# A change to a kernel

A Trainium2 kernel in raw Bass. Each change is traced through the code before it is run; then its result is given, and at the end why.

## The inputs

From the reference program:

~~~python
D_MODEL = 1024
BATCH = 1
SEQ = 512
DEPTH = 2
CHUNK = 64
D_MIX = D_MODEL
CONV_CH = D_MIX // 4
CONV_WIDTH = 31
HEAD_DIM = 64
N_Q_HEADS = (D_MIX // 2) // HEAD_DIM
N_KV_HEADS = 2
Q_PER_KV = N_Q_HEADS // N_KV_HEADS
ATTN_WIDTH = N_Q_HEADS * HEAD_DIM
KV_WIDTH = N_KV_HEADS * HEAD_DIM
WINDOW = 128
WINDOW_CHUNKS = WINDOW // CHUNK
ROPE_THETA = 500000.0
ROPE_DIM = HEAD_DIM // 4
GMLP_WIDTH = D_MIX // 4
GMLP_HEADS = 4
GMLP_HEAD_DIM = GMLP_WIDTH // GMLP_HEADS
GMLP_BLOCK = 128
OFF_CONV = 0
OFF_Q = OFF_CONV + 2 * CONV_CH
OFF_K = OFF_Q + ATTN_WIDTH
OFF_V = OFF_K + KV_WIDTH
OFF_GMLP = OFF_V + KV_WIDTH
D_IN = OFF_GMLP + 2 * GMLP_WIDTH
N_EXPERTS = 16
N_GROUPS = 4
EXPERTS_PER_GROUP = N_EXPERTS // N_GROUPS
TOP_K = 2
D_EXPERT = D_MODEL // 2
LN_EPS = 1e-5
DN_ALPHA = (2 * DEPTH) ** 0.25
DN_BETA = (8 * DEPTH) ** -0.25
kernel_name = 'hybrid_conv_swa_gmlp_moe_block'
_drawn_inputs = setup_inputs
def setup_inputs(seed: int = 0) -> dict:
    key = jax.random.key(seed)
    ks = jax.random.split(key, 24)
    f32 = jnp.float32
    def nrm(k, shape, scale):
        return jax.random.normal(k, shape, f32) * scale
    return {
        'x': nrm(ks[0], (BATCH, SEQ, D_MODEL), 1.0),
        'w_in': nrm(ks[1], (DEPTH, D_MODEL, D_IN), D_MODEL ** -0.5),
        'b_in': nrm(ks[2], (DEPTH, D_IN), 0.02),
        'conv_w': nrm(ks[3], (DEPTH, CONV_WIDTH, CONV_CH), CONV_WIDTH ** -0.5),
        'conv_b': nrm(ks[4], (DEPTH, CONV_CH), 0.02),
        'conv_ln_g': 1.0 + nrm(ks[5], (DEPTH, CONV_CH), 0.02),
        'conv_ln_b': nrm(ks[6], (DEPTH, CONV_CH), 0.02),
        'attn_sinks': nrm(ks[7], (DEPTH, N_Q_HEADS), 0.5),
        'gmlp_ln_g': 1.0 + nrm(ks[8], (DEPTH, GMLP_WIDTH), 0.02),
        'gmlp_ln_b': nrm(ks[9], (DEPTH, GMLP_WIDTH), 0.02),
        'gmlp_w_s': nrm(ks[10], (DEPTH, GMLP_HEADS, GMLP_BLOCK, GMLP_BLOCK), GMLP_BLOCK ** -0.5),
        'gmlp_b_s': 1.0 + nrm(ks[11], (DEPTH, GMLP_HEADS, GMLP_BLOCK), 0.02),
        'w_out': nrm(ks[12], (DEPTH, D_MIX, D_MODEL), (D_MIX ** -0.5) * DN_BETA),
        'b_out': nrm(ks[13], (DEPTH, D_MODEL), 0.02),
        'ln_mix_g': 1.0 + nrm(ks[14], (DEPTH, D_MODEL), 0.02),
        'ln_mix_b': nrm(ks[15], (DEPTH, D_MODEL), 0.02),
        'w_router': nrm(ks[16], (D_MODEL, N_EXPERTS), D_MODEL ** -0.5),
        'router_bias': nrm(ks[17], (N_EXPERTS,), 0.01),
        'exp_w_gate': nrm(ks[18], (DEPTH, N_EXPERTS, D_MODEL, D_EXPERT), D_MODEL ** -0.5),
        'exp_w_up': nrm(ks[19], (DEPTH, N_EXPERTS, D_MODEL, D_EXPERT), D_MODEL ** -0.5),
        'exp_w_down': nrm(ks[20], (DEPTH, N_EXPERTS, D_EXPERT, D_MODEL), (D_EXPERT ** -0.5) * DN_BETA),
        'ln_ffn_g': 1.0 + nrm(ks[21], (DEPTH, D_MODEL), 0.02),
        'ln_ffn_b': nrm(ks[22], (DEPTH, D_MODEL), 0.02),
    }
def setup_inputs(seed=0):
    import zlib
    import numpy as np
    out = dict(_drawn_inputs(seed))
    spreads = {}
    factors = {'conv_b': 3.059,
     'conv_ln_g': 4.06,
     'conv_ln_b': 5.261,
     'attn_sinks': 29.626,
     'gmlp_ln_g': 5.831,
     'gmlp_ln_b': 7.469,
     'gmlp_b_s': 5.387}
    for name, (base, spread) in spreads.items():
        noise = np.random.default_rng([zlib.crc32(name.encode()), seed]).standard_normal(out[name].shape)
        drawn = base * np.exp(spread * noise) if base else spread * noise
        out[name] = __import__('jax').numpy.asarray(drawn.astype(out[name].dtype))
    for name, factor in factors.items():
        out[name] = (out[name] * factor).astype(out[name].dtype)
    return out
~~~

## The kernel

This version passes the check below. Parts that the changes do not touch are left out, as marked.

~~~python
from contextlib import ExitStack
import numpy as np
import concourse.bass as bass
from concourse import mybir
F32 = mybir.dt.float32
BF16 = mybir.dt.bfloat16
I32 = mybir.dt.int32
F32R = mybir.dt.float32r
ALU = mybir.AluOpType
ACT = mybir.ActivationFunctionType
AX = mybir.AxisListType
P = 128
D = 1024
KD = D // P
T = 512
TT = T // P
DEPTH = 2
# ... lines 18 to 27 left out
E = 16
# ... lines 29 to 33 left out
ALPHA = (2 * DEPTH) ** 0.25
PIECE = 256
NPIECE = D_IN // PIECE
MAXCH = 64
CH = 64
# ... lines 39 to 42 left out
K_ID, K_IOTA, K_SUM, K_KG, K_TOK, K_OFF, K_LAST = 0, 128, 256, 272, 276, 284, 285
NCONST = 289
# ... lines 45 to 52 left out
def build(nc, a):
    ctx = ExitStack()
    with ctx:
# ... lines 56 to 63 left out
        slot.append([sb(f"w_{n}2", [P, 4096]) for n in ("gate", "up", "down")])
# ... lines 65 to 67 left out
        moex = sb("moex", [P, KD * T])
        xTh = shared("xTh", xT_at, KD * T, F32R)
        low_at = nc.sbuf_base
        moew = sb("moew", [P, KD * T])
        xTl = shared("xTl", low_at, KD * T, F32R)
        xtok = sb("xtok", [P, TT, D])
# ... lines 74 to 80 stand in the diff
        silu = moemem[0:64, 2048:2560]
        he = moex[:, 1792:2048]
        qr = slot[0][0][:, 0:2048].rearrange("p (m t) -> p m t", m=4)
        gv = slot[0][0][:, 2048:3072].rearrange("p (j c) -> p j c", j=TT)
        kr = slot[0][0][:, 3072:3584]
        rows3 = slot[0][0][:, 0:3072].rearrange("p (r n) -> p r n", r=3)
# ... lines 87 to 90 left out
        ycomb = [slot[1][1][:, D * j:D * j + D] for j in range(TT)]
# ... lines 92 to 108 left out
        cst = sb("cst", [P, NCONST])
        col = sb("col", [P, NCOL])
        wr = moemem[:, 2048:2048 + KD * E].rearrange("p (k e) -> p k e", k=KD)
        ident = cst[:, K_ID:K_ID + P]
# ... lines 113 to 116 left out
        small = sb("small", [P, 160])
        startf = sb("startf", [P, DEPTH, E + 1])
        starti = sb("starti", [P, DEPTH * (E + 1)], I32)
        toki = sb("toki", [P, MAXCH], I32)
        gatef = sb("gatef", [P, MAXCH])
        gather_idx = sb("gather_idx", [P, 1], I32)
        scatter_idx = sb("scatter_idx", [P, 1], I32)
        idle = sb("idle", [P, 2])
        eps = small[:, 0:1]
        mhalf = small[:, 1:5]
        bn6 = small[:, 8:20]
        mv = small[:, 20:28]
# ... lines 129 to 136 stand in the diff
        lg, ex, sel, lose, key, oh1, oh2, kk = (
            scr[:, 64 * i:64 * i + 64].rearrange("p (j e) -> p j e", j=TT) for i in range(8))
        oh12 = scr[:, 320:448].rearrange("p (r n) -> p r n", r=2)
        pr = scr[:, 512:608].rearrange("p (g m) -> p g m", m=6)
        gsc, gkey, ing = (scr[:, 608 + 16 * i:624 + 16 * i].rearrange("p (j g) -> p j g", j=TT) for i in range(3))
        r4 = [scr[:, 656 + 4 * i:660 + 4 * i] for i in range(6)]
# ... lines 143 to 163 left out
        bank = [ctx.enter_context(nc.psum_tensor(f"bank{i}", [P, 512], F32)) for i in range(8)]
        x1d = [nc.dram_tensor(f"x1_rows{l}", [T, D], F32, kind="Internal").ap() for l in range(DEPTH)]
        yd = [nc.dram_tensor(f"y_rows{l}", [T, D], F32, kind="Internal").ap() for l in range(DEPTH)]
# ... lines 167 to 205 left out
        idx_set, gathered, first_in, dst_set, scattered = (
            sem(n) for n in ("idx_set", "gathered", "first_in", "dst_set", "scattered"))
        gather_sent, scatter_sent = sem("gather_sent"), sem("scatter_sent")
        xg_moved, xg_turned, xgT_set = sem("xg_moved"), sem("xg_turned"), sem("xgT_set")
        wide_half, wide_first, wide_done, narrow_done = sem("wide_half"), sem("wide_first"), sem("wide_done"), sem("narrow_done")
        silu_set, he_set, he_turned, heT_set, y_set = (
            sem(n) for n in ("silu_set", "he_set", "he_turned", "heT_set", "y_set"))
        y_in = [sem(f"y_in{i}") for i in range(TT)]
        row_set = [sem(f"row_set{j}") for j in range(TT)]
        zero_set, y_zeroed, x1_in = sem("zero_set"), sem("y_zeroed"), sem("x1_in")
        last_set, y_added = sem("last_set"), sem("y_added")
# ... lines 217 to 225 left out
        def first_chunk(eng, l, e):
            return eng.value_load(starti[0:1, bass.ds(l * (E + 1) + e, 1)], min_val=l * E + e,
                                  max_val=(l + 1) * (MAXCH // DEPTH - 1) - (E - e))
        def turned(q, j, i):
            return bank[2 * j + i] if q % 2 else bank[4 * i + j]
        def shifted(l, ffn):
            return (0, 2) if ffn and l + 1 < DEPTH else (0, 1, 2)
# ... lines 233 to 240 left out
        def _(sp):
# ... lines 242 to 268 left out
            def load_rows(l):
                sp.wait_ge(wide_done, first_chunk(sp, l, E - 2) * 2)
                for j in range(TT):
                    sp.dma_start(ycomb[j], x1d[l][P * j:P * j + P, :]).then_inc(x1_in, 16)
            def zero_choices():
                sp.wait_ge(zero_set, 1)
                for l in range(DEPTH):
                    for j in range(TT):
                        sp.dma_start(yd[l][P * j:P * j + P, :], moemem[:, 0:D]).then_inc(y_zeroed, 16)
            for l in range(DEPTH):
                if l == 0:
# ... lines 280 to 285 left out
                    sp.sem_inc(wraw_in[0], 16)
                    sp.dma_start(col[:, :], a["cols"][l]).then_inc(col_in, 16)
                    load_piece(l, 1)
                    sp.dma_start(cst[:, :], a["const"]).then_inc(const_in, 16)
# ... lines 290 to 334 left out
                starts = [first_chunk(sp, l, e) for e in range(1, E - 1)]
# ... lines 336 to 341 left out
                if l + 1 == DEPTH:
                    load_rows(l)
            for j in range(TT):
                sp.wait_ge(row_set[j], DEPTH)
# ... lines 346 to 348 left out
        def _(pe):
# ... lines 350 to 353 left out
            def project(l):
# ... lines 355 to 430 left out
            def turn_values(l):
# ... lines 432 to 435 left out
                for j in range(TT):
                    mm = pe.transpose(bank[6][:, P * j:P * j + P], vT[:, P * j:P * j + P], ident)
                mm.then_inc(v_turned, 1)
            def turn_gates(l):
                pe.wait_ge(proj_act, l * len(PROJ_ACT) + PROJ_ACT.index(11) + 1)
                for j in range(TT):
                    for m in range(2):
                        mm = pe.transpose(bank[2 + j // 2][:, GM * (j % 2) + P * m:GM * (j % 2) + P * m + P],
                                          gvT[:, m, P * j:P * j + P], ident)
# ... lines 445 to 464 left out
            def scores(l, b):
                n = TT * l + b
                if b == 0:
                    pe.wait_ge(rot_used, 5 * (l + 1))
                    pe.wait_ge(mask_set, l + 1)
                else:
                    pe.wait_ge(p_done, n)
                for m in range(4):
                    for c in (2 * b, 2 * b + 1):
                        for g in range(2):
                            o, h = (64, 64) if c == 0 else (0, P)
                            mm = pe.matmul(bank[4 + g][64 * (c % 2):64 * (c % 2) + 64, P * m + o:P * m + P],
                                           qr[64 * g:64 * g + 64, m, 64 * c:64 * c + 64],
                                           kr[64 * g:64 * g + 64, 64 * c + 64 - h:64 * c + 64], start=True, stop=True)
                            if m == 3:
                                mm.then_inc(s_done, 1)
            def turn_probs(l, b):
                n = TT * l + b
                pe.wait_ge(pn_done, n + 1)
                if b == 0:
                    pe.wait_ge(v_set, l + 1)
                    pe.wait_ge(cen_set, 2 * (l + 1))
                else:
                    pe.wait_ge(pt_act, n)
                    pe.wait_ge(pt_dve, n)
                if b == 1:
                    pe.wait_ge(conv_norm, 2 * (l + 1))
                for h in range(NQ):
                    mm = pe.transpose(bank[6 + h // 4][:, P * (h % 4):P * (h % 4) + P], Pm[b % 2][:, h, :], ident)
                mm.then_inc(pt_done, 1)
            def attend(l, b):
                n = TT * l + b
                pe.wait_ge(pt_act, n + 1)
                pe.wait_ge(pt_dve, n + 1)
                if b > 0:
                    pe.wait_ge(o_low, n)
                else:
                    pe.wait_ge(voff_in, 32 * (l + 1))
                    pe.wait_ge(gvh_set, l + 1)
                for c in range(2):
                    for g in range(2):
                        mm = pe.matmul(bank[3][64 * g:64 * g + 64, 256 * c:256 * c + 256],
                                       vmem[:, 1 - c, b, 64 * g:64 * g + 64],
                                       PT[:, 4 * g:4 * g + 4, 64 * c:64 * c + 64], start=True, stop=True)
                mm.then_inc(o_done, 1)
            def spatial(l, m):
                pe.wait_ge(gvn_set, l + 1)
                pe.wait_ge(gm_in, 96 * (l + 1))
                pe.wait_ge(ws_zeroed, l + 1)
                if m == 1:
                    pe.wait_ge(gm_raw, 2 * l + 1)
                for j in range(TT):
                    for g in range(2):
                        h = 2 * m + g
                        mm = pe.matmul(bank[2][64 * g:64 * g + 64, P * j:P * j + P], gv[:, j, 64 * h:64 * h + 64],
                                       wsT[:, h, :], start=True, stop=True)
                mm.then_inc(gm_done, 1)
# ... lines 522 to 535 left out
            def out_first(l, j):
                if j == 0:
                    pe.wait_ge(proj_act, len(PROJ_ACT) * (l + 1))
                    pe.wait_ge(conv_low, 2 * (l + 1))
                if j == 2:
                    pe.wait_ge(gm_raw, 2 * (l + 1))
                pe.wait_ge(o_low, TT * l + j + 1)
                mm = out_rows(l, 0, j, 0, 6)
                if j == TT - 1:
                    mm.then_inc(op_quarter, 1)
            def out_second(l):
                pe.wait_ge(gm_low, 2 * (l + 1))
                for j in range(TT):
                    out_rows(l, 0, j, 6, KD).then_inc(op_half, 1)
                for j in range(TT):
                    out_rows(l, 1, j, 0, KD).then_inc(op_done, 1)
                    if j >= 2:
                        turn(2 * l, j - 2)
            def turn(q, j):
                if q % 2:
                    pe.wait_ge(row_set[j], q // 2 + 1)
                else:
                    pe.wait_ge(ln_out, TT * (q // 2) + j + 1)
                for k in range(KD):
                    mm = pe.transpose(turned(q, j, k // 4)[:, P * (k % 4):P * (k % 4) + P],
                                      xtok[:, j, P * k:P * k + P], ident)
                mm.then_inc(tr_done, 1)
            def logits_high(l, j):
                if j == 0:
                    pe.wait_ge(tr_low, 2 * (TT * 2 * l + 1))
                elif j == 1:
                    pe.wait_ge(tr_high, 2 * (TT * 2 * l + 2))
                else:
                    pe.wait_ge(tr_low, 2 * (TT * 2 * l + 2))
                    pe.wait_ge(tr_high, 2 * (TT * 2 * l + j + 1))
                pe.wait_ge(wr_low, 1)
                for k in range(KD):
                    pe.matmul(bank[score_bank(j)][0:2 * E, 0:P], wrs[:, k, :], xparts[0][:, k, P * j:P * j + P],
                              start=(k == 0), stop=False)
            def logits_low(l, j):
                pe.wait_ge(tr_low, 2 * (TT * 2 * l + j + 1))
                for k in range(KD):
                    mm = pe.matmul(bank[score_bank(j)][0:E, 0:P], wrp[0][:, k, :], xparts[1][:, k, P * j:P * j + P],
                                   start=False, stop=(k == KD - 1))
                mm.then_inc(lgT_done, 1)
            def turn_scores(l):
                for j in range(TT):
                    pe.wait_ge(lgT_set, TT * l + j + 1)
                    mm = pe.matmul(bank[2][:, E * j:E * j + E], lgT[:, P * j:P * j + P],
                                   cst[0:2 * E, K_SUM:K_SUM + E], start=True, stop=True)
                mm.then_inc(lg_done, 1)
            def route(l):
                idle_products(24)
                pe.wait_ge(rt_sel, l + 1)
                for j in range(TT + 1):
                    own = j < TT
                    for i in range(j):
                        mm = pe.matmul(bank[2][:, E * j:E * j + E], onesb[:, :], selb[:, i, :],
                                       start=(i == 0), stop=(not own and i == j - 1))
                    if own:
                        pe.matmul(bank[2][:, E * j:E * j + E], utri[:, :], selb[:, j, :], start=(j == 0), stop=True)
                mm.then_inc(rk_done, 1)
                pe.wait_ge(first_hot, l + 1)
                for j in range(TT):
                    mm = pe.matmul(bank[1][:, 0:2], hot_first[:, j, :, :], tok_r[:, 2 * j:2 * j + 2],
                                   start=(j == 0), stop=(j == TT - 1))
                mm.then_inc(first_done, 1)
                idle_products(16)
                pe.wait_ge(start_set, l + 1)
                starts = [first_chunk(pe, l, e) for e in range(6)]
                for q in range(2 * TT):
                    if q % TT == 0:
                        pe.wait_ge(rt_hot, 2 * l + q // TT + 1)
                    mm = pe.matmul(bank[3][:, 0:MAXCH], hot_slot[:, q, :, :], hot_rows[:, q, :],
                                   start=(q == 0), stop=(q == 2 * TT - 1))
                mm.then_inc(tab_done, 1)
                starts += [first_chunk(pe, l, e) for e in range(6, 12)]
                return starts
            def late_tables(l):
                pe.wait_ge(rt_late, l + 1)
                for q in range(2 * TT):
                    mm = pe.matmul(bank[6][:, 0:2 * MAXCH], hot_slot[:, q, :, :], hot_gate[:, q, :],
                                   start=(q == 0), stop=(q == 2 * TT - 1))
                mm.then_inc(late_done, 1)
            def idle_products(n):
                for _ in range(n):
                    pe.matmul(bank[7][:, 0:256], wrs[:, 0:4, :], wrs[:, :, :], start=True, stop=True)
            def turn_gathered(l):
                for i in range(4):
                    mm = pe.transpose(bank[4][:, P * i:P * i + P], xg[:, P * i:P * i + P], ident)
                mm.then_inc(xg_turned, 1)
            def turn_hidden(c, i):
                pe.wait_ge(he_set, c * 4 + 2 * (i + 1))
                pe.transpose(bank[2 + i][:, 0:P], he[:, P * i:P * i + P], ident).then_inc(he_turned, 1)
            def widen(e, k, i):
                w = weights(e, k // 4)[:, k % 4, :]
                x = xgT[:, k % 4, k // 4, :]
                return [pe.matmul(bank[i][CH * n:CH * n + CH, 0:256], x, w[:, 512 * n + 256 * i:512 * n + 256 * i + 256],
                                  start=(k == 0), stop=(k == KD - 1)) for n in range(2)]
            def narrow(e, k):
                wd = weights(e, DOWN)
                return [pe.matmul(bank[5][CH * n:CH * n + CH, :], heT[:, k, :], wd[:, k, 512 * n:512 * n + 512],
                                  start=(k == 0), stop=(k == KF - 1)) for n in range(2)]
            def chunk(l, e, c):
                weights_in(pe, l, e, HIGH_K)
                pe.wait_ge(xgT_set, c + (l + 1))
                for k in range(4):
                    for i in range(2):
                        mms = widen(e, k, i)
                for mm in mms:
                    mm.then_inc(wide_half, 1)
                weights_in(pe, l, e, LOW_K)
                for i, done in ((0, wide_first), (1, wide_done)):
                    for k in range(4, KD):
                        mms = widen(e, k, i)
                    for mm in mms:
                        mm.then_inc(done, 1)
                turn_hidden(c, 0)
                pe.wait_ge(xg_moved, c * 2 + 2)
                turn_gathered(l)
                weights_in(pe, l, e, DOWN)
                pe.wait_ge(y_set, c + 1)
                pe.wait_ge(heT_set, c * 2 + 1)
                narrow(e, 0)
                turn_hidden(c, 1)
                narrow(e, 1)
                pe.wait_ge(heT_set, c * 2 + 2)
                narrow(e, 2)
                for mm in narrow(e, 3):
                    mm.then_inc(narrow_done, 1)
            def add_choices(l, end):
                def whole(j, h):
                    if h == 0:
                        pe.wait_ge(y_in[j], 16 * (l + 1))
# ... lines 670 to 730 stand in the diff
                return col[:, C_BIN + i:C_BIN + i + 1]
            def tile(l, t):
                act.wait_ge(proj_done, PROJ * l + t + 1)
                return bank[t if t < 4 else t % 2][:, :]
            def piece(l, q):
                n = PIECES * l + q
# ... lines 737 to 742 left out
            def project(l):
                if l == 0:
# ... lines 745 to 751 left out
                    act.sem_inc(piece_high, 1)
# ... lines 753 to 756 left out
                for m in range(2):
# ... lines 758 to 762 left out
                    act.sem_inc(proj_act, 1)
# ... lines 764 to 850 left out
            def gathered_turned(c, l):
                act.wait_ge(xg_turned, c + (l + 1))
                act.activation(xgT, bank[4][:, :].rearrange("p (i h s) -> p i h s", i=4, h=2), ACT.Copy)\
                   .then_inc(xgT_set, 1)
            def gate_silu(c, i):
                act.wait_ge((wide_first, wide_done)[i], c * 2 + 2)
                act.activation(silu[:, 256 * i:256 * i + 256], bank[i][CH:P, 0:256], ACT.Silu).then_inc(silu_set, 1)
            def result(c, b):
                act.wait_ge(narrow_done, c * 2 + 2)
                act.activation(ysb[b], bank[5][:, :], ACT.Copy, scale=gatef[:, bass.ds(c, 1)]).then_inc(y_set, 1)
            def chunk(l, c, last):
                gate_silu(c, 0)
                gate_silu(c, 1)
                gathered_turned(c + 1, l)
                act.wait_ge(late_set, l + 1)
                if last and l + 1 < DEPTH:
                    act.wait_ge(narrow_done, first_chunk(act, l, E - 1) * 2)
# ... lines 868 to 874 stand in the diff
            for l in range(DEPTH):
                project(l)
                heads_high(l, 1)
                copy_turned(l, 2)
                softmax(l, 3)
# ... lines 880 to 903 left out
                first, end = first_chunk(act, l, 0), first_chunk(act, l, E)
                gathered_turned(first, l)
                with act.Fori(first, end - 1) as c:
                    chunk(l, c, False)
                chunk(l, end - 1, True)
                if l + 1 < DEPTH:
# ... lines 910 to 920 left out
        def _(dve):
            chain = [0]
            def link(x):
                chain[0] += 1
                x.then_inc(dve_chain, 1)
                dve.wait_ge(dve_chain, chain[0])
# ... lines 927 to 932 left out
            def rope(l, n, x):
                dve.wait_ge(rot_done, 5 * l + n + 1)
                dve.wait_ge(mixc_in, 16 * (l + 1))
                link(dve.tensor_tensor(tmp[:, 0:T], bank[4 + n % 2][:, :], sinT, ALU.mult))
                link(dve.tensor_tensor(x, x, cosT, ALU.mult))
                link(dve.tensor_tensor(x, x, tmp[:, 0:T], ALU.add))
                dve.sem_inc(rot_used, 1)
            def gate_conv(l, m):
                dve.wait_ge(proj_done, PROJ * l + 2 * m + 2)
                dve.wait_ge(sig_set, 2 * l + m + 1)
                link(dve.scalar_tensor_tensor(glu[:, m, TAPS - 1:], bank[2 * m + 1][:, :],
                                              col[:, C_BIN + 2 * m + 1:C_BIN + 2 * m + 2], u[:, m, :], ALU.add, ALU.mult))
                dve.sem_inc(proj_dve, 1)
                dve.sem_inc(glu_read, 1)
            def taps(m, lo, hi):
                w = C_CW + TAPS * m
                acc = [bank[6 - 4 * m][:, :], bank[7 - 4 * m][:, :]]
                for k in range(lo, hi):
                    x, wk, o = glu[:, m, k:k + T], col[:, w + k:w + k + 1], acc[k % 2]
                    if k == 0:
                        y = dve.tensor_scalar(o, x, wk, col[:, C_CB + m:C_CB + m + 1], ALU.mult, ALU.add)
                    elif k == 1:
                        y = dve.tensor_scalar(o, x, wk, None, ALU.mult)
                    else:
                        y = dve.scalar_tensor_tensor(o, x, wk, o, ALU.mult, ALU.add)
# ... lines 958 to 960 left out
                if hi == TAPS:
                    dve.wait_ge(dve_chain, chain[0])
                    dve.sem_inc(odd_taps, 1)
            def join_taps(l, m):
                dve.wait_ge(odd_copied, 2 * l + m + 1)
                dve.tensor_tensor(cv[:, m, :], bank[6 - 4 * m][:, :], cv[:, m, :], ALU.add).then_inc(conv_acc, 1)
            def softmax_max(l, b):
# ... lines 968 to 973 left out
                link(dve.scalar_tensor_tensor(smax[i], smax[i], HD ** -0.5, col[:, C_SINK:C_SINK + NQ],
                                              ALU.mult, ALU.max))
                dve.tensor_scalar(snmax[i], smax[i], -1.0, None, ALU.mult)
                link(dve.tensor_tensor(ses[i], col[:, C_SINK:C_SINK + NQ], smax[i], ALU.subtract))
                dve.sem_inc(s_max, 1)
            def softmax_norm(l, b):
# ... lines 980 to 982 left out
                link(dve.tensor_tensor(ssum[i], ssum[i], ses[i], ALU.add))
                link(dve.reciprocal(ssum[i], ssum[i]))
                dve.tensor_tensor(Pm[i], Pm[i], ssum[i].unsqueeze(2).broadcast_to([P, NQ, P]), ALU.mult).then_inc(pn_done, 1)
# ... lines 986 to 991 left out
            def gmlp(l, m):
                dve.wait_ge(gm_done, 2 * l + m + 1)
                bc = bsp[:, m, :].unsqueeze(1).broadcast_to([P, TT, P])
                ps = bank[2][:, :].rearrange("p (j i) -> p j i", j=TT)
                link(dve.tensor_tensor(gmr[:, m, :].rearrange("p (j i) -> p j i", j=TT), ps, bc, ALU.add))
                dve.tensor_tensor(gmr[:, m, :], gmr[:, m, :], u[:, m, :], ALU.mult).then_inc(gm_raw, 1)
# ... lines 998 to 1017 left out
            def norm_in(l, j, ffn):
                q = 2 * l + ffn
                if ffn:
                    dve.wait_ge(y_added, 2 * (TT * l + j + 1))
# ... lines 1022 to 1026 left out
                link(dve.tensor_scalar(ve[:, j:j + 1], mv[:, 2 * j + 1:2 * j + 2],
                                       EPS / ALPHA ** 2 if ffn else EPS, None, ALU.add))
                dve.sem_inc(ln_var, 1)
            def add_mix(l, j, n):
                x = xtok[:, j, 512 * n:512 * n + 512]
                link(dve.scalar_tensor_tensor(x, x, ALPHA, bank[4 * n + j][:, :], ALU.mult, ALU.add))
                link(dve.bn_stats(bnm[j][:, 6 * n:6 * n + 6], x))
            def norm_out(l, j, ffn):
                q = TT * (2 * l + ffn) + j
                dve.wait_ge(ln_rstd, q + 1)
                dve.wait_ge(ln_norm, q + 1)
                if not ffn:
                    dve.wait_ge(ln_out, TT * l + j)
# ... lines 1040 to 1054 stand in the diff
                    norm_in(l, j, 0)
                    dve.scalar_tensor_tensor(xtok[:, j, :], xtok[:, j, :], mv[:, 2 * j:2 * j + 1],
                                             rows3[:, 1, :], ALU.subtract, ALU.mult).then_inc(ln_norm, 1)
                    if j == TT - 1:
                        norm_out(l, j, 0)
                    if j >= 2:
                        columns_low(2 * l, j - 2)
            def norm_ffn(l, j):
                norm_in(l, j, 1)
                for h in range(2):
                    c = slice(512 * h, 512 * h + 512)
                    x = dve.scalar_tensor_tensor(xtok[:, j, c], bank[2 * j + h][:, :], mv[:, 2 * j:2 * j + 1],
                                                 rffn[:, 0, c], ALU.subtract, ALU.mult)
# ... lines 1068 to 1070 left out
            def bc3(x, n):
                return x.unsqueeze(2).broadcast_to([P, x.shape[1], n])
            def route(l):
# ... lines 1074 to 1079 left out
                dve.sem_inc(rt_sub, 1)
                dve.wait_ge(rt_exp, l + 1)
                link(dve.tensor_reduce(tot, ex, AX.X, ALU.add))
                rb = col[:, C_RB:C_RB + E].unsqueeze(1).broadcast_to([P, TT, E])
                link(dve.tensor_tensor(sel, rb, bc3(tot, E), ALU.mult))
                link(dve.tensor_tensor(sel, ex, sel, ALU.add))
                s4 = sel.rearrange("p j (g m) -> p (j g) m", g=G)
                dve.tensor_tensor(pr[:, :, 0:3], s4[:, :, 0:3], s4[:, :, 1:4], ALU.add)
                dve.tensor_tensor(pr[:, :, 3:5], s4[:, :, 0:2], s4[:, :, 2:4], ALU.add)
                dve.tensor_tensor(pr[:, :, 5:6], s4[:, :, 0:1], s4[:, :, 3:4], ALU.add)
# ... lines 1090 to 1094 left out
                dve.tensor_reduce(lose.rearrange("p j e -> p (j e)"),
                                  beat.rearrange("p g (e f) -> p (g e) f", f=EG), AX.X, ALU.add)
                link(dve.tensor_reduce(gsc.rearrange("p j g -> p (j g)"), pr, AX.X, ALU.max))
                link(dve.tensor_reduce(m1, gsc, AX.X, ALU.max))
                link(dve.tensor_tensor(gkey, gsc, bc3(m1, G), ALU.is_equal))
                link(dve.tensor_tensor(gkey, gkey, cst[:, K_KG:K_KG + G].unsqueeze(1).broadcast_to([P, TT, G]), ALU.mult))
                link(dve.tensor_reduce(m1, gkey, AX.X, ALU.max))
                link(dve.tensor_tensor(gkey, gkey, bc3(m1, G), ALU.is_equal))
                own = gkey.rearrange("p j g -> p (j g)").unsqueeze(2).broadcast_to([P, TT * G, EG])
                by_group = [x.rearrange("p j (g m) -> p (j g) m", g=G) for x in (lose, selb[:, :, :], oh1, oh2)]
                link(dve.scalar_tensor_tensor(by_group[1], by_group[0], 2.0, own, ALU.is_lt, ALU.mult))
                dve.sem_inc(rt_sel, 1)
# ... lines 1107 to 1110 left out
                dve.tensor_scalar(away, selb[:, :, 0], 1.0, 1000.0, ALU.subtract, ALU.mult)
                dve.memset(zero16, 0.0)
                dve.scalar_tensor_tensor(by_group[2], by_group[0], 1.0, own, ALU.is_lt, ALU.mult)
                link(dve.scalar_tensor_tensor(by_group[3], by_group[0], 1.0, own, ALU.is_equal, ALU.mult))
                dve.wait_ge(rk_done, l + 1)
                iota = cst[:, K_IOTA:K_IOTA + P]
                rank = bank[2][:, 0:TT * E].rearrange("p (j e) -> p j e", j=TT)
                link(dve.tensor_tensor(rank0, rank[:, :, 0], away, ALU.add))
                slots = iota[:, 0:CH].unsqueeze(1).unsqueeze(1).broadcast_to([P, TT, 2, CH])
                dve.tensor_tensor(hot_first, slots,
                                  rank0.unsqueeze(2).unsqueeze(3).broadcast_to([P, TT, 2, CH]), ALU.is_equal)\
# ... lines 1122 to 1124 left out
                link(dve.tensor_scalar(counted, cnt, float(CH - 1), None, ALU.add))
                link(dve.tensor_scalar(counted, counted, CHLOG, None, ALU.logical_shift_right))
                link(dve.tensor_scalar(nch, counted, 1.0, None, ALU.max))
                link(dve.tensor_tensor_scan(startf[:, l, 1:E + 1], nch, zero16, startf[:, l, 0:1], ALU.add, ALU.add))
                dve.tensor_copy(starti[:, l * (E + 1):(l + 1) * (E + 1)], startf[:, l, :]).then_inc(start_set, 1)
                dve.wait_ge(first_done, l + 1)
                dve.tensor_tensor(first_tok[:, :], bank[1][:, 0:1], cst[:, K_OFF:K_OFF + 1], ALU.add).then_inc(first_set, 1)
                stb = startf[:, l, 0:E].unsqueeze(1).broadcast_to([P, TT, E])
                link(dve.scalar_tensor_tensor(comb.rearrange("p (j e) -> p j e", j=TT), stb, float(CH), rank,
                                              ALU.mult, ALU.add))
                link(dve.tensor_tensor(kk2, comb.unsqueeze(1).broadcast_to([P, 2, TT * E]), oh12, ALU.mult))
                link(dve.tensor_reduce(place, kk2.rearrange("p r (j e) -> p (r j) e", j=TT), AX.X, ALU.add))
                whole, chunk_of, slot_of = (placei[:, 8 * i:8 * i + 8] for i in range(3))
                link(dve.tensor_copy(whole, place))
                dve.tensor_scalar(chunk_of, whole, CHLOG, None, ALU.logical_shift_right)
                link(dve.tensor_scalar(slot_of, whole, CH - 1, None, ALU.bitwise_and))
                link(dve.tensor_tensor(hot_chunk, iota[:, 0:MAXCH].unsqueeze(1).broadcast_to([P, 8, MAXCH]),
                                       bc3(chunk_of, MAXCH), ALU.is_equal))
                link(dve.tensor_tensor(hot_rows, hot_chunk, bc3(cst[:, K_TOK:K_TOK + 8], MAXCH), ALU.mult))
                for h in range(2):
                    at = slot_of[:, TT * h:TT * h + TT].unsqueeze(2).unsqueeze(3).broadcast_to([P, TT, 2, CH])
                    dve.tensor_tensor(hot_slot[:, TT * h:TT * h + TT, :, :], slots, at, ALU.is_equal).then_inc(rt_hot, 1)
                link(dve.tensor_tensor(kk2, ex.rearrange("p j e -> p (j e)").unsqueeze(1).broadcast_to([P, 2, TT * E]),
                                       oh12, ALU.mult))
                link(dve.tensor_reduce(gt, kk2.rearrange("p r (j e) -> p (r j) e", j=TT), AX.X, ALU.add))
                dve.wait_ge(tab_done, l + 1)
                link(dve.tensor_scalar(toki[:, :], bank[3][:, 0:MAXCH], cst[:, K_OFF:K_OFF + 1], None, ALU.add))
                dve.sem_inc(tab_set, 1)
                link(dve.tensor_tensor(m1, gt[:, 0:TT], gt[:, TT:2 * TT], ALU.add))
                link(dve.reciprocal(m1, m1))
                dve.scalar_tensor_tensor(gt[:, 0:TT], gt[:, 0:TT], 1.0 / ALPHA, m1, ALU.mult, ALU.mult)
                link(dve.scalar_tensor_tensor(gt[:, TT:2 * TT], gt[:, TT:2 * TT], 1.0 / ALPHA, m1, ALU.mult, ALU.mult))
                link(dve.tensor_copy(gt_high, gt))
                link(dve.tensor_tensor(gt, gt, gt_high.bitcast(F32), ALU.subtract))
                dve.tensor_tensor(hot_gate[:, :, 0:MAXCH], hot_chunk, bc3(gt_high.bitcast(F32), MAXCH), ALU.mult)
                dve.tensor_tensor(hot_gate[:, :, MAXCH:2 * MAXCH], hot_chunk, bc3(gt, MAXCH), ALU.mult)                   .then_inc(rt_late, 1)
            def late_out(l):
                dve.wait_ge(late_done, l + 1)
                dve.tensor_reduce(gatef[:, :], bank[6][:, 0:2 * MAXCH].rearrange("p (h c) -> p c h", h=2), AX.X, ALU.add)                   .then_inc(late_set, 1)
            def hidden(c, i):
                dve.wait_ge(silu_set, c * 2 + (i + 3))
                for b in range(2):
                    dve.tensor_tensor(he[CH * b:CH * b + CH, P * i:P * i + P], bank[i][0:CH, P * b:P * b + P],
                                      silu[:, 256 * i + P * b:256 * i + P * b + P], ALU.mult).then_inc(he_set, 1)
            def hidden_turned(c, i):
                dve.wait_ge(he_turned, c * 2 + (i + 3))
                dve.tensor_copy(heT[:, 2 * i:2 * i + 2, :], bank[2 + i][:, 0:P].rearrange("p (k s) -> p k s", k=2))\
                   .then_inc(heT_set, 1)
            def move_gathered(c, l):
                dve.wait_ge(gathered, c * 16)
                dve.wait_ge(xg_turned, c + l)
                dve.tensor_copy(gather_idx[:, :], toki[:, bass.ds(c + 1, 1)]).then_inc(xg_moved, 1)
                dve.tensor_copy(xg, xg_next).then_inc(xg_moved, 1)
            def chunk(l, c):
                for i in range(2):
                    hidden(c, i)
                    hidden_turned(c, i)
# ... lines 1182 to 1185 left out
            dve.sem_inc(eps_set, 1)
# ... lines 1187 to 1193 left out
            dve.sem_inc(piece_low, 1)
            piece_lows(0, 1)
            for l in range(DEPTH):
# ... lines 1197 to 1214 left out
                dve.sem_inc(mask_set, 1)
# ... lines 1216 to 1219 left out
                dve.sem_inc(v_set, 1)
# ... lines 1221 to 1230 left out
                dve.tensor_scalar(cve, bank[7][:, 0:TT], EPS, None, ALU.add).then_inc(cvar_set, 1)
# ... lines 1232 to 1235 left out
                link(dve.tensor_scalar(ve, mv.rearrange("p (j s) -> p s j", s=2)[:, 1, :], EPS, None, ALU.add))
                dve.sem_inc(gvar_set, 1)
                dve.wait_ge(crs_set, l + 1)
                dve.scalar_tensor_tensor(diag, ident.unsqueeze(1).broadcast_to([P, TT, P]), float(CONV),
                                         crs.unsqueeze(2).broadcast_to([P, TT, P]), ALU.mult, ALU.mult)\
                   .then_inc(diag_set, 1)
                dve.wait_ge(grstd_set, l + 1)
                for j in range(TT):
                    link(dve.tensor_scalar(gv[:, j, :], gsrc[j], mv[:, 2 * j:2 * j + 1], rstd[:, j:j + 1],
                                           ALU.subtract, ALU.mult))
                dve.sem_inc(gvh_set, 1)
                dve.wait_ge(spread_done, l + 1)
                dve.wait_ge(cen_set, 2 * (l + 1))
                for m in range(2):
                    dve.tensor_tensor(cv[:, m, :], cv[:, m, :], bank[7][:, :], ALU.mult).then_inc(conv_norm, 1)
# ... lines 1251 to 1267 left out
                if l == 0:
                    dve.wait_ge(wr_high, 1)
                    dve.wait_ge(const_in, 16)
                    dve.tensor_copy(tok_r[:, :].rearrange("p (j n) -> p j n", j=TT), bc3(cst[:, K_TOK:K_TOK + TT], 2))
# ... lines 1272 to 1282 left out
                route(l)
                late_out(l)
                dve.wait_ge(start_set, l + 1)
                first, end = first_chunk(dve, l, 0), first_chunk(dve, l, E)
                move_gathered(first + 1, l)
                with dve.Fori(first, end - 1) as c:
                    chunk(l, c)
                    move_gathered(c + 2, l)
                chunk(l, end - 1)
                hot_last(l, end)
                if l + 1 < DEPTH:
# ... lines 1294 to 1297 left out
                if l + 1 < DEPTH:
# ... lines 1299 to 1302 left out
                if l + 1 < DEPTH:
# ... lines 1304 to 1306 left out
        def _(pool):
            chain = [0]
            def link(x):
                chain[0] += 1
                x.then_inc(pool_chain, 1)
                pool.wait_ge(pool_chain, chain[0])
# ... lines 1313 to 1317 left out
            def norm(l, ffn):
# ... lines 1319 to 1323 left out
                def shift(j):
                    if j in shifted(l, ffn):
                        pool.wait_ge(ln_scaled, before + shifted(l, ffn).index(j) + 1)
                        pool.tensor_tensor(xtok[:, j, :], xtok[:, j, :], rffn[:, 1, :] if ffn else rows3[:, 2, :], ALU.add)\
# ... lines 1328 to 1330 left out
                for j in range(TT):
                    if not ffn:
                        spread_of(j)
                    elif l + 1 == DEPTH:
# ... lines 1335 to 1343 left out
                if ffn and l + 1 < DEPTH:
# ... lines 1345 to 1349 left out
            def gather(c, l):
                gather_rows(l, xg_next, gather_idx).then_inc(gathered, 16)
            def scatter(l):
                pool.sem_inc(scatter_sent, 1)
                pool.indirect_dma_start(y_halves[l], bass.IndirectOffsetOnAxis(ap=scatter_idx[:, :], axis=0), ysb[0], None,
                                        bounds_check=2 * T - 1, oob_is_err=False, compute_op=ALU.add).then_inc(scattered, 16)
            def gather_rows(l, to, rows):
# ... lines 1357 to 1370 stand in the diff
                if l == 0:
                    pool.wait_ge(piece_low, 2)
                for q in range(2 if l == 0 else 3, 7):
                    piece_lows(l, q)
                pool.wait_ge(mask_set, l + 1)
# ... lines 1376 to 1386 left out
                for i, op in ((0, ALU.mult), (1, ALU.add)):
                    link(pool.tensor_tensor(gv, gv, rowm[:, GM * i:GM * i + GM].unsqueeze(1).broadcast_to([P, TT, GM]), op))
                pool.sem_inc(gvn_set, 1)
# ... lines 1390 to 1393 left out
                link(pool.tensor_scalar(rows3[:, 0, :], rows3[:, 0, :], 1.0 / ALPHA, None, ALU.mult))
# ... lines 1395 to 1398 left out
                for j in range(TT):
                    pool.tensor_tensor(xtok[:, j, :], xtok[:, j, :], rows3[:, 0, :], ALU.add).then_inc(xb_done, 1)
                norm(l, 0)
                pool.wait_ge(x1_stored, 16 * TT * (l + 1))
                pool.memset(scatter_idx[:, :], 2 * OOB).then_inc(dst_set, 1)
                pool.wait_ge(first_set, l + 1)
                gather_rows(l, xg, first_tok).then_inc(first_in, 16)
                pool.wait_ge(tab_set, l + 1)
                first, end = first_chunk(pool, l, 0), first_chunk(pool, l, E)
                pool.tensor_copy(gather_idx[:, :], toki[:, bass.ds(first + 1, 1)]).then_inc(idx_set, 1)
                pool.wait_ge(idx_set, l + 1)
# ... lines 1410 to 1423 stand in the diff
                if l + 1 < DEPTH:
                    pool.wait_ge(piece_low, (PIECES - 1) * (l + 1) + 1)
                    piece_lows(l + 1, 1)
                norm(l, 1)
def constants():
# ... lines 1429 to 1433 left out
    c[:, K_IOTA:K_IOTA + P] = p[None, :]
# ... lines 1435 to 1439 left out
    c[:, K_OFF] = 2 * OOB + p // CH
    for j in range(TT):
        c[:, K_LAST + j] = -(P * j + (p // CH) / 2)
# ... lines 1443 to 1456 left out
def kernel(**inputs):
# ... lines 1458 to 1469 left out
    def columns(v):
        return v.reshape(DEPTH, -1, P).transpose(0, 2, 1)
    conv_w = x["conv_w"].transpose(0, 2, 1).reshape(DEPTH, 2, P, TAPS).transpose(0, 2, 1, 3).reshape(DEPTH, P, 2 * TAPS)
    percol = np.concatenate([
        columns(b_in), conv_w, columns(x["conv_b"]), columns(x["conv_ln_g"]), columns(x["conv_ln_b"]),
        np.broadcast_to(x["attn_sinks"][:, None, :], (DEPTH, P, NQ)),
        np.broadcast_to(x["router_bias"][None, None, :], (DEPTH, P, E))], axis=2)
    const, mixc = constants()
    def paired(w):
        n = w.shape[-2] // (2 * P)
        return w.reshape(DEPTH * E, n, 2, P, D).transpose(0, 1, 3, 2, 4).reshape(DEPTH * E, n * 2 * P, D)
# ... lines 1481 to 1498 left out
~~~

## The check

Each version is built for the chip and then run in the instruction-level simulator with its race detector on. The run must end, and the outputs must be finite and agree with the reference within bounds. A version can fail by a data race, a semaphore race, a deadlock, NaN or inf, wrong values, a read of memory that it has not written, or a refusal by the build. The simulator fills memory that was never written with NaN and refuses most reads of bytes that still belong to an earlier tile.

## Change 1, to the kernel above

~~~diff
--- before.py
+++ after.py
@@ -74,7 +74,7 @@
         xparts = [x[:, :].rearrange("p (k t) -> p k t", k=KD) for x in (xTh, xTl)]
         xgT = moex[:, 0:512].rearrange("p (i h s) -> p i h s", i=4, h=2)
         heT = moex[:, 512:768].rearrange("p (k s) -> p k s", k=KF)
-        last_hot = moex[:, 768:1792].rearrange("p (b j t) -> p b j t", b=2, j=TT)
+        last_hot = moex[:, 768:1280].rearrange("p (j t) -> p j t", j=TT)
         moemem = sb("moemem", [P, 2560])
         xg_next, xg = moemem[:, 0:512], moemem[:, 512:1024]
         ysb = [moemem[:, 1024:1536], moemem[:, 1536:2048]]
@@ -129,8 +129,8 @@
         ve = small[:, 28:32]
         rstd = small[:, 32:36]
         cve, crs = small[:, 36:40], small[:, 40:44]
-        last_tok = small[:, 44:46]
-        last_at = small[:, 104:112].rearrange("p (b j) -> p b j", b=2)
+        last_tok = small[:, 44:45]
+        last_at = small[:, 104:108]
         bnm = [small[:, 112 + 12 * j:124 + 12 * j] for j in range(TT)]
         smax, snmax, ses, ssum = ([small[:, 48 + 32 * b + 8 * i:56 + 32 * b + 8 * i] for b in range(2)]
                                   for i in range(4))
@@ -670,61 +670,21 @@
                     if 2 * j + h == 4:
                         pe.wait_ge(xgT_set, end + (l + 1))
                     pe.matmul(bank[2 * j + h][:, :], ident, ycomb[j][:, 512 * h:512 * h + 512], start=True, stop=False)
-                def chosen(j, b):
+                def chosen(j):
                     for h in range(2):
-                        mm = pe.matmul(bank[2 * j + h][:, :], last_hot[CH * h:CH * h + CH, b, j, :],
-                                       ysb[b][CH * h:CH * h + CH, :], start=False, stop=(b == 1))
-                        if b == 1:
-                            mm.then_inc(y_added, 1)
-                whole(0, 0)
-                whole(0, 1)
+                        pe.matmul(bank[2 * j + h][:, :], last_hot[CH * h:CH * h + CH, j, :],
+                                  ysb[1][CH * h:CH * h + CH, :], start=True, stop=False)
+                def whole(j):
+                    pe.wait_ge(y_in[j], 16 * (l + 1))
+                    for h in range(2):
+                        pe.matmul(bank[2 * j + h][:, :], ident, ycomb[j][:, 512 * h:512 * h + 512],
+                                  start=False, stop=True).then_inc(y_added, 1)
                 pe.wait_ge(last_set, l + 1)
-                chosen(0, 0)
+                pe.wait_ge(xgT_set, end + (l + 1))
                 pe.wait_ge(y_set, end + 1)
-                chosen(0, 1)
-                for j in range(1, TT):
-                    for h in range(2):
-                        whole(j, h)
-                    for b in range(2):
-                        chosen(j, b)
-            pe.sem_inc(he_turned, 2)
-            for l in range(DEPTH):
-                project(l)
-                attend(l, 0)
-                turn_probs(l, 1)
-                scores(l, 3)
-                spatial(l, 0)
-                attend(l, 1)
-                turn_probs(l, 2)
-                out_first(l, 0)
-                spatial(l, 1)
-                attend(l, 2)
-                out_first(l, 1)
-                turn_probs(l, 3)
-                out_first(l, 2)
-                attend(l, 3)
-                out_first(l, 3)
-                out_second(l)
-                logits_high(l, 0)
-                logits_low(l, 0)
-                logits_high(l, 1)
-                turn(2 * l, 2)
-                turn(2 * l, 3)
-                logits_low(l, 1)
-                for j in (2, 3):
-                    logits_high(l, j)
-                    logits_low(l, j)
-                turn_scores(l)
-                starts = route(l)
-                pe.wait_ge(first_in, 16 * (l + 1))
-                turn_gathered(l)
-                late_tables(l)
-                for e in range(E):
-                    if len(starts) <= E:
-                        starts.append(first_chunk(pe, l, len(starts)))
-                    with pe.Fori(starts[e], starts[e + 1]) as c:
-                        chunk(l, e, c)
-                add_choices(l, starts[E])
+                for j in range(TT):
+                    chosen(j)
+                    whole(j)
         @block.scalar
         def _(act):
             def bias(i):
@@ -868,7 +828,7 @@
                     piece(l + 1, 0)
                     piece(l + 1, 1)
                 if not last:
-                    act.wait_ge(scattered, (c + 2) * 16)
+                    act.wait_ge(scattered, (c + 1) * 16)
                 result(c, 1 if last else 0)
             act.sem_inc(y_set, 1)
             act.sem_inc(silu_set, 2)
@@ -1040,15 +1000,10 @@
                 dve.scalar_tensor_tensor(xtok[:, j, :], xtok[:, j, :], rstd[:, j:j + 1], rffn[:, 1, :] if ffn else rows3[:, 2, :],
                                          ALU.mult, ALU.add).then_inc(row_set[j] if ffn else ln_out, 1)
             def hot_last(l, end):
-                for b in range(2):
-                    link(dve.tensor_scalar(last_tok[:, b:b + 1], toki[:, bass.ds(end - (2 - b), 1)], 0.5, None, ALU.mult))
-                link(dve.tensor_tensor(last_at, last_tok.unsqueeze(2).broadcast_to([P, 2, TT]),
-                                       cst[:, K_LAST:K_LAST + TT].unsqueeze(1).broadcast_to([P, 2, TT]), ALU.add))
-                for b in range(2):
-                    x = dve.tensor_tensor(last_hot[:, b, :, :],
-                                          cst[:, K_IOTA:K_IOTA + P].unsqueeze(1).broadcast_to([P, TT, P]),
-                                          last_at[:, b, :].unsqueeze(2).broadcast_to([P, TT, P]), ALU.is_equal)
-                x.then_inc(last_set, 1)
+                link(dve.tensor_scalar(last_tok, toki[:, bass.ds(end - 1, 1)], 0.5, None, ALU.mult))
+                link(dve.tensor_scalar(last_at, cst[:, K_LAST:K_LAST + TT], last_tok[:, 0:1], None, ALU.add))
+                dve.tensor_tensor(last_hot, cst[:, K_IOTA:K_IOTA + P].unsqueeze(1).broadcast_to([P, TT, P]),
+                                  last_at.unsqueeze(2).broadcast_to([P, TT, P]), ALU.is_equal).then_inc(last_set, 1)
             def norm_mix(l):
                 dve.wait_ge(rows_in, 32 * l + 16)
                 for j in range(TT):
@@ -1357,14 +1312,16 @@
                 pool.sem_inc(gather_sent, 1)
                 return pool.indirect_dma_start(to, None, x1_halves[l], bass.IndirectOffsetOnAxis(ap=rows[:, :], axis=0),
                                                bounds_check=2 * T - 1, oob_is_err=False)
-            def chunk(l, c):
-                pool.wait_ge(xg_moved, c * 2 + 2)
-                gather(c + 2, l)
-                pool.wait_ge(scattered, (c + 1) * 16)
+            def send(l, c):
+                pool.wait_ge(scattered, c * 16)
                 pool.tensor_copy(scatter_idx[:, :], toki[:, bass.ds(c - 1, 1)]).then_inc(dst_set, 1)
                 pool.wait_ge(dst_set, c + 1)
                 pool.wait_ge(y_set, c + 1)
                 scatter(l)
+            def chunk(l, c):
+                pool.wait_ge(xg_moved, c * 2 + 2)
+                gather(c + 2, l)
+                send(l, c)
             link(pool.memset(moemem[:, 0:1536], 0.0))
             pool.sem_inc(zero_set, 1)
             for l in range(DEPTH):
@@ -1410,14 +1367,13 @@
                 gather(first + 1, l)
                 pool.wait_ge(y_zeroed, 16 * TT * DEPTH)
                 pool.wait_ge(dst_set, first + 1)
-                for _ in range(2):
-                    scatter(l)
+                scatter(l)
                 pool.wait_ge(xg_moved, first * 2 + 2)
                 gather(first + 2, l)
                 with pool.Fori(first + 1, end - 1) as c:
                     chunk(l, c)
+                send(l, end - 1)
                 pool.wait_ge(scattered, end * 16)
-                pool.sem_inc(dst_set, 1)
                 pool.wait_ge(x1_in, 16 * TT * (l + 1))
                 for j in range(TT):
                     pool.dma_start(ycomb[j], yd[l][P * j:P * j + P, :], accum_op=ALU.add).then_inc(y_in[j], 16)
~~~

### Trace

1. The diff, hunk by hunk.
 - Line 74: `last_hot` shrinks from `moex[:, 768:1792]`, shape [P,2,4,128], to `moex[:, 768:1280]`, shape [P,4,128].
 - Line 129: `last_tok` becomes `small[:, 44:45]`, and `last_at` becomes `small[:, 104:108]`.
 - Line 670 (61 lines become 21): in the PE block `chosen(j, b)` becomes `chosen(j)` with `start=True`, a new `whole(j)` closes the group and increments `y_added`, and the waits on `last_set`, `xgT_set`, `y_set` move to the front. The lines after `add_choices`, from `pe.sem_inc(he_turned, 2)` through `add_choices(l, starts[E])`, are also on the minus side.
 - Line 868: ACT waits `scattered` at `(c + 1) * 16` instead of `(c + 2) * 16`.
 - Line 1040: DVE `hot_last` builds one chunk's one-hot instead of two.
 - Line 1357: Pool gets `send(l, c)`, called by `chunk`.
 - Line 1410: one opening scatter instead of two, `send(l, end - 1)` after the loop, and the closing `pool.sem_inc(dst_set, 1)` is gone.

2. The new views. `last_hot` covers 4 * 128 = 512 columns, 768 to 1280, clear of `heT` (512:768) and `he` (1792:2048). `last_tok` is [P,1] and `last_at` [P,4], inside the columns that the old views held. This closes by arithmetic.

3. `hot_last`. `toki[:, bass.ds(end - 1, 1)]` times 0.5 goes to `last_tok`, linked. `last_at = cst[:, K_LAST:K_LAST + TT] + last_tok[:, 0:1]` uses a [P,1] fp32 pointer scalar, which the Trainium skill allows on the Vector engine. That skill also warns that a [P,1] statistic is read stale by the next instruction with no semaphore; the `link` around the first op supplies it. The second op is linked too, and the third writes [P,4,128] and increments `last_set` once. Closed.

4. The scatter count. Let first = 0, end = 31 in layer 0.
 - Opening: `memset(scatter_idx, 2 * OOB)` raises `dst_set` to 1; `wait_ge(dst_set, first + 1)` is 1; one scatter brings `scattered` to 16.
 - `send(l, 1)`: waits `scattered` 16, copies `toki` column 0, `dst_set` becomes 2, waits 2, waits `y_set` 2 (initial 1 plus result 0), scatters; `scattered` reaches 32.
 - `send(l, 16)`: waits 256, `dst_set` 17, `y_set` 17, leaves 272.
 - `send(l, 30)`: waits 480, `toki` column 29, `dst_set` 31, `y_set` 31 (result 29 done), leaves 496 = end * 16, the next wait.
 - Layer 1, first = 31: memset makes `dst_set` 32 = first + 1. The removed `sem_inc(dst_set, 1)` is thus balanced by the increment inside the extra `send`. The counts agree.

5. ACT against that. `result(c, 0)` writes `ysb[0]` after `scattered >= (c + 1) * 16`. For c = 0 that is the opening scatter; for c = 1 it is 32, which is the scatter of result 0. In general count c + 1 is the scatter of result c − 1, so `ysb[0]` is free before it is overwritten. Could ACT and Pool wait on each other? Pool's `send(c)` needs `y_set` c + 1, which result c − 1 gives, and that needs `scattered` c * 16, which the previous `send` gave. No cycle here. The last result goes to `ysb[1]` and is added by `chosen`, so chunk end − 2 is scattered and chunk end − 1 is added on chip: each once.

6. The new `add_choices`. For each j and h, `chosen` runs two matmuls: `start=True, stop=False` into `bank[2 * j + h]`, whole bank, M = 128. `whole` then adds `ident` times `ycomb[j]` with `start=False, stop=True` and increments `y_added`; per j that is 2, as `norm_in` expects with `2 * (TT * l + j + 1)`. Both matmuls name the same bank and columns, so by the Trainium skill the first clears the written bits and the second accumulates. `chosen` is a K = 64 product on partitions 64h to 64h+63 for both operands, which match. The old inner `def whole(j, h)` remains above and is rebound by the later `def whole(j)`; only the latter is called. `wait_ge(xgT_set, end + (l + 1))` now precedes every write, covering bank 4. This function is sound in itself.

7. Who calls it? The question is whether the PE's driver code still exists. The minus side holds `pe.sem_inc(he_turned, 2)`, `for l in range(DEPTH):`, `project(l)`, `attend(l, 0)` and so on through `add_choices(l, starts[E])`. The plus side ends with

 `for j in range(TT):` / `chosen(j)` / `whole(j)`

 followed directly by the context line `@block.scalar`. Was it moved elsewhere? The hunk headers test this: the first two hunks keep line numbers, the third goes from 61 lines to 21, which is −40, and the next hunk starts at 868 in the old file and 828 in the new. So no lines were put back in between, and no later hunk is in the PE block. The loop in the plus lines sits at the indentation of `add_choices`'s body, so it too belongs to that uncalled function.

8. Consequence on PE. `project`, `scores`, `turn_probs`, `route`, `chunk` and `add_choices` are defined, but no printed line calls them at block level. The four unseen lines 350 to 353 stand before `def project(l)`, so they cannot call it as a local name already bound. The PE stream therefore holds no projection matmul.

9. Who waits on it? ACT's `tile` has `act.wait_ge(proj_done, PROJ * l + t + 1)`, at least 1 for l = 0, t = 0. DVE's `gate_conv` has `dve.wait_ge(proj_done, PROJ * l + 2 * m + 2)`, 2 for the first call. Projections are PE's product, and both engines read `bank[...]` of them. Later waits such as `xg_turned`, `he_turned`, `lg_done`, `first_done`, `tab_done` have their only printed increments in PE functions as well. Pool stops at `first_set` at the latest, since DVE sets it only after `first_done`; SP stops at `row_set`. Nothing times these waits out in the program.

10. Could another failure come earlier? The readers of the PSUM banks stand behind the waits of step 9, so no unwritten PSUM is read past them. No operand in the diff is illegal, and the uncalled Python functions are valid syntax.

11. Weighing. The scatter renumbering, the one-hot and the accumulation order all close. What remains is certain on every schedule: the removed driver leaves PE without instructions, `proj_done` stays at 0, and ACT and DVE stand at their first wait on it in layer 0 with the others behind them. The forecast is a hang.

Verdict before the run: it deadlocks (chance of passing: 2 in 100).

### Result

The version deadlocked.

~~~text
DeadlockException: Deadlock detected!
simulate(): machine quiescent with 11 timeline(s) still parked — deadlock:
  The program has branches, so an instruction said to be still to come may never run.
  Core 0: ACT is stuck at I-727 (Activation, kernel.py:721): proj_done (Sem140) is 0 and must be >= 1. Nothing found on this core adds to it.
  Core 0: DVE is stuck at I-1299 (EventSemaphore, just before kernel.py:903): proj_done (Sem140) is 0 and must be >= 2. Nothing found on this core adds to it.
  Core 0: PE is stuck at I-3106 (EventSemaphore): barrier_Pool_Activation_PE_DVE_SP_release (Sem97) is 0 and must be >= 1. PL I-3113 (EventSemaphore) would add 4, but comes 189 instructions after I-2711, where PL is stuck.
  Core 0: PL is stuck at I-2711 (TensorTensor, kernel.py:1271): piece_high (Sem137) is 2 and must be >= 3. ACT I-731 (Activation, kernel.py:702) would add 1, but comes 2 instructions after I-727, where ACT is stuck; 19 more instructions would add to it.
  Core 0: SP is stuck at I-85 (DM
~~~

## Trying a fix

Step 7 found it: the PE driver after `add_choices` was deleted. ACT at `proj_done` 1 and DVE at 2 see 0, with no increment found; PL waits for ACT's `piece_high`. SP's line is cut. Restoring that driver supplies the products while keeping the new accumulation.

~~~diff
--- before.py
+++ after.py
@@ -686,4 +686,42 @@
                     chosen(j)
                     whole(j)
+            pe.sem_inc(he_turned, 2)
+            for l in range(DEPTH):
+                project(l)
+                attend(l, 0)
+                turn_probs(l, 1)
+                scores(l, 3)
+                spatial(l, 0)
+                attend(l, 1)
+                turn_probs(l, 2)
+                out_first(l, 0)
+                spatial(l, 1)
+                attend(l, 2)
+                out_first(l, 1)
+                turn_probs(l, 3)
+                out_first(l, 2)
+                attend(l, 3)
+                out_first(l, 3)
+                out_second(l)
+                logits_high(l, 0)
+                logits_low(l, 0)
+                logits_high(l, 1)
+                turn(2 * l, 2)
+                turn(2 * l, 3)
+                logits_low(l, 1)
+                for j in (2, 3):
+                    logits_high(l, j)
+                    logits_low(l, j)
+                turn_scores(l)
+                starts = route(l)
+                pe.wait_ge(first_in, 16 * (l + 1))
+                turn_gathered(l)
+                late_tables(l)
+                for e in range(E):
+                    if len(starts) <= E:
+                        starts.append(first_chunk(pe, l, len(starts)))
+                    with pe.Fori(starts[e], starts[e + 1]) as c:
+                        chunk(l, e, c)
+                add_choices(l, starts[E])
         @block.scalar
         def _(act):
~~~

The restored calls put the projections and every later PE increment back in their former order. The new tail now runs for the first time: one opening scatter plus `send` through `end - 1` gives `end * 16`, `dst_set` balances, and `y_added` rises by two per row tile. The last chunk comes from `ysb[1]`, the rest from scatters. A left-out wait on `scatter_sent` with the old offset is the main risk; the printed counts favour a pass. Chance of passing: 88 in 100.

The patched version ran through, but was refused by a rule of the check.

~~~text
negative_wait: it waits on a semaphore against a negative constant, or a register that may be negative, for which a chip waits for ever: leave such a wait out: ['Pool_tmp_7859', 'Pool_tmp_8054']
~~~

### A second try, on top of the first

The first fault is gone: the restored PE driver lets the run finish, and a refusal it hid now shows. Each layer adds one Pool wait computed by subtraction: `send(l, end - 1)` waits for `scattered` at `c * 16`, which is `end * 16 - 16`. Two layers likely give the two named `Pool_tmp` registers; the message names no line. In fact `end` is at least 16, but the rule rejects a register that may be negative. The repair must still order the index copy after the previous scatter. `y_set` at `c + 1` counts result `c - 1`, before which ACT waits for `scattered` at `c * 16`. Taking that wait first makes the Pool's own one redundant in the loop and after it. Its other waits in `send`, `c + 1`, become plain `end`.

~~~diff
--- before.py
+++ after.py
@@ -1352,8 +1352,7 @@
                                                bounds_check=2 * T - 1, oob_is_err=False)
             def send(l, c):
-                pool.wait_ge(scattered, c * 16)
+                pool.wait_ge(y_set, c + 1)
                 pool.tensor_copy(scatter_idx[:, :], toki[:, bass.ds(c - 1, 1)]).then_inc(dst_set, 1)
                 pool.wait_ge(dst_set, c + 1)
-                pool.wait_ge(y_set, c + 1)
                 scatter(l)
             def chunk(l, c):
~~~

No wait in `send` has a negative offset now. Before each index copy, `y_set` carries ACT's wait for all earlier scatters, so `scatter_idx` is free and scatters stay one at a time; each increment of `scattered` also follows the earlier waits. No count changes and no cycle arises: result `c - 1` needs only the scatters already sent. The risks are a flagged register that comes from another expression, or a race checker that does not follow the order through ACT. Chance of passing: 88 in 100.

The patched version passed the check.

The run confirms that the restored driver, the new scatter count and the accumulation pass together (the patched version was not run on a chip), and that `send` needs no wait of its own on `scattered`. The two patches together cure the deadlock and the refusal. The second one only meets the check's rule: `end` is at least 16, so `end * 16 - 16` is never negative, and the wait it removes would have been met on a chip. It gives up copying the index before the wait on `y_set`; the reordering and the removal were not tested apart. That the two registers come from `end * 16 - 16`, and the risk about `scatter_sent`, were guesses. The uncalled `def whole(j, h)` can go.

## Why change 1 failed

Two rules decide the case. A wait whose only increments sit in functions that nobody calls is never met; this follows from the code and the message. The earlier kernel was protected by the loop after `add_choices`, which called `project` and the rest of the PE's work. On a chip the engines also synchronise only through semaphores, as the Trainium skill states, so the version without that loop would hang there too.

The second rule is the check's own: no wait may compare against a negative constant or a register that may be negative. The earlier Pool code waited for `scattered` at `(c + 1) * 16` and, after the loop, at `end * 16`, with nothing subtracted. The wait that the change put in `send` could go because its order already came through ACT. The Pool waits for a result, and ACT had waited for the earlier scatters before it wrote that result.

The trace in hindsight. Step 7 decided it, and its line arithmetic holds: 61 to 21 lines matches 868 to 828, so nothing was moved.

Step 9 is false in "SP stops at `row_set`": the message has SP stuck at I-85, early in its stream, and the printed `load_rows` waits on `wide_done` before `row_set` anyway. Step 11 is false in "leaves PE without instructions": PE has at least the barrier wait I-3106. Step 6 is false in "For each j and h, `chosen` runs two matmuls": the code runs one for each j and h, which is two for each j.

Step 4 has the right values, 496 among them, but did not ask how the wait in `send(l, end - 1)` is computed, so the refusal was not foreseen. For the same reason step 11 claims too much when it says that the scatter renumbering closes: its values do, but the check refused a wait. Step 5 already held what the last patch needed: ACT's own wait on `scattered` before each result that goes to `ysb[0]`. The patched version passes with the counts of step 4 and the accumulation of step 6 unchanged; beyond the restored driver it drops only the Pool's wait on `scattered` in `send` and moves the wait on `y_set` ahead of the index copy.

To carry over. When a change rewrites the last helper function of an engine's block, check that the calls after it survive, and that each semaphore other engines wait on still has an increment in code that is called. When it calls a helper with a smaller index, such as `end - 1`, check what each wait in the helper then compares against.
